# A change to a kernel

A Trainium2 kernel in Tile. Each change is traced through the code before it is run; then its result is given, and at the end why.

## The inputs

From the reference program:

~~~python
D_MODEL = 1024
BATCH = 1
SEQ = 1024
DEPTH = 1
D_INNER = 2 * D_MODEL
D_ATTN = D_INNER // 2
D_SSM = D_INNER - D_ATTN
SB_HEAD_DIM = 64
SB_HEADS = D_ATTN // SB_HEAD_DIM
SSM_HEAD_DIM = 64
SSM_HEADS = D_SSM // SSM_HEAD_DIM
SSM_GROUPS = 2
SSM_STATE = 128
CONV_WIDTH = 4
SSD_CHUNK = 128
Q_BLOCK = 128
NORM_EPS = 1e-6
D_XBC = D_SSM + 2 * SSM_GROUPS * SSM_STATE
D_PROJ = 4 * D_ATTN + D_XBC + SSM_HEADS + D_SSM
DT_MIN = 1e-3
DT_MAX = 1e-1
kernel_name = "hybrid_stickbreak_ssd_layer"
_drawn_inputs = setup_inputs
def setup_inputs(seed: int = 0) -> dict:
    key = jax.random.key(seed)
    ks = jax.random.split(key, 16)
    f = jnp.float32
    nrm = jax.random.normal
    x = nrm(ks[0], (BATCH, SEQ, D_MODEL), f)
    c = nrm(ks[1], (BATCH, D_MODEL), f)
    w_ada = nrm(ks[2], (DEPTH, D_MODEL, 3 * D_MODEL), f) * D_MODEL ** -0.5
    b_ada = 0.02 * nrm(ks[3], (DEPTH, 3 * D_MODEL), f)
    norm_in_gain = 1.0 + 0.1 * nrm(ks[4], (DEPTH, D_MODEL), f)
    w_in = nrm(ks[5], (DEPTH, D_MODEL, D_PROJ), f) * D_MODEL ** -0.5
    conv_w = nrm(ks[6], (DEPTH, CONV_WIDTH, D_XBC), f) * CONV_WIDTH ** -0.5
    conv_b = 0.02 * nrm(ks[7], (DEPTH, D_XBC), f)
    dt0 = jnp.exp(jax.random.uniform(ks[8], (DEPTH, SSM_HEADS), f, math.log(DT_MIN), math.log(DT_MAX)))
    dt_bias = dt0 + jnp.log(-jnp.expm1(-dt0))
    a_log = jnp.log(jax.random.uniform(ks[9], (DEPTH, SSM_HEADS), f, 1.0, 16.0))
    d_skip = 1.0 + 0.1 * nrm(ks[10], (DEPTH, SSM_HEADS), f)
    sb_norm_gain = 1.0 + 0.1 * nrm(ks[11], (DEPTH, D_ATTN), f)
    ssm_norm_gain = 1.0 + 0.1 * nrm(ks[12], (DEPTH, D_SSM), f)
    w_out = nrm(ks[13], (DEPTH, D_INNER, D_MODEL), f) * D_INNER ** -0.5
    norm_f_gain = 1.0 + 0.1 * nrm(ks[14], (D_MODEL,), f)
    return {"x": x, "c": c, "w_ada": w_ada, "b_ada": b_ada, "norm_in_gain": norm_in_gain,
            "w_in": w_in, "conv_w": conv_w, "conv_b": conv_b, "dt_bias": dt_bias,
            "a_log": a_log, "d_skip": d_skip, "sb_norm_gain": sb_norm_gain,
            "ssm_norm_gain": ssm_norm_gain, "w_out": w_out, "norm_f_gain": norm_f_gain}
def setup_inputs(seed=0):
    import zlib
    import numpy as np
    out = dict(_drawn_inputs(seed))
    spreads = {}
    factors = {'conv_b': 7.982, 'd_skip': 4.35}
    for name, (base, spread) in spreads.items():
        noise = np.random.default_rng([zlib.crc32(name.encode()), seed]).standard_normal(out[name].shape)
        drawn = base * np.exp(spread * noise) if base else spread * noise
        out[name] = jnp.asarray(drawn.astype(out[name].dtype))
    for name, factor in factors.items():
        out[name] = (out[name] * factor).astype(out[name].dtype)
    return out
~~~

## The kernel

This version passes the check below. Parts that the changes do not touch are left out, as marked.

~~~python
from contextlib import ExitStack
import concourse.bass as bass
import concourse.tile as tile
from concourse import mybir
from concourse.masks import make_identity
from concourse._compat import with_exitstack
F32 = mybir.dt.float32
F32R = mybir.dt.float32r
AF = mybir.ActivationFunctionType
ALU = mybir.AluOpType
AX = mybir.AxisListType
P = 128
S = 1024
D = 1024
KT = 8
TB = 8
HALF = 512
DP = 6672
EPS = 1e-6
C_Q, C_K, C_V, C_Z, C_XBC, C_DT, C_ZS = 0, 1024, 2048, 3072, 4096, 5632, 5648
@with_exitstack
def hybrid_layer_kernel(
# ... lines 23 to 40 left out
):
    nc = tc.nc
    pinned = [False]
    def K(ins):
        return tc.keep_in_program_order(ins) if pinned[0] else ins
    class Engine:
        def __init__(self, eng):
            self.eng = eng
        def __getattr__(self, name):
            op = getattr(self.eng, name)
            return lambda *args, **kw: K(op(*args, **kw))
    V, A, G, SP = Engine(nc.vector), Engine(nc.scalar), Engine(nc.gpsimd), Engine(nc.sync)
    T = nc.tensor
    cp = ctx.enter_context(tc.tile_pool(name="cp", bufs=1))
    hp = ctx.enter_context(tc.tile_pool(name="hp", bufs=1))
    wp = ctx.enter_context(tc.tile_pool(name="wp", bufs=2))
    sp = ctx.enter_context(tc.tile_pool(name="sp", bufs=2))
    dr = ctx.enter_context(tc.tile_pool(name="dr", bufs=1, space=bass.MemoryType.DRAM))
    pj = ctx.enter_context(tc.tile_pool(name="pj", bufs=2, space=bass.MemoryType.PSUM))
    pz = ctx.enter_context(tc.tile_pool(name="pz", bufs=4, space=bass.MemoryType.PSUM))
    pt = ctx.enter_context(tc.tile_pool(name="pt", bufs=1, space=bass.MemoryType.PSUM))
    pv = ctx.enter_context(tc.tile_pool(name="pv", bufs=1, space=bass.MemoryType.PSUM))
    uid = [0]
    def mk(pool, tag, shape, dtype=F32, bufs=None):
        uid[0] += 1
        kw = {} if bufs is None else {"bufs": bufs}
        return pool.tile(shape, dtype, tag=tag, name=f"{tag}_{uid[0]}", **kw)
    def const(name, shape, dtype=F32):
        return cp.tile(shape, dtype, tag=name, name=name)
    def big(dtype=F32):
        return mk(sp, "big", [P, S], dtype, bufs=8)
    def duo(dtype=F32):
        return mk(sp, "be", [P, 2, S], dtype, bufs=4)
    def bank(pool, tag):
        return mk(pool, tag, [P, HALF])
    rows = mk(sp, "cbm", [P, 2, P], bufs=2)[:, 0, :]
# ... lines 77 to 96 left out
        G.affine_select(out=tri, in_=ones, compare_op=ALU.is_ge, fill=0.0, base=0,
                        pattern=[[1, P]], channel_multiplier=-1)
        tmp4 = mk(sp, "st", [P, 4, P], bufs=2)
        trigt = tmp4[:, 0, :]
        G.affine_select(out=trigt, in_=ones, compare_op=ALU.is_gt, fill=0.0, base=0,
                        pattern=[[-1, P]], channel_multiplier=1)
# ... lines 103 to 124 left out
        cw = const("cw", [P, 60])
# ... lines 126 to 130 left out
    def run(gen):
        for _ in gen:
            pass
    def chain(*gens):
        for g_ in gens:
            yield from g_
    def weave(*parts, until_first=False):
        live = [[g_, tot, 0.0] for g_, tot in parts]
        head = live[0]
        while live if not until_first else head in live:
            it = min(live, key=lambda z: z[2] / z[1])
            try:
                it[2] += next(it[0])
            except StopIteration:
                live.remove(it)
    h_hi, h_lo = [None] * KT, [None] * KT
    def wtile(dtype, tag):
        return mk(wp, tag, [P, 544], dtype, bufs={"raw": 2, "whi": 4, "wlo": 4}[tag])
    def split(raw, n, room=None):
        hi, lo = room or (wtile(F32R, "whi")[:, :n], wtile(F32R, "wlo")[:, :n])
        if pinned[0]:
            V.tensor_copy(hi, raw[:, :n])
        else:
            A.copy(hi, raw[:, :n])
        G.tensor_tensor(lo, raw[:, :n], hi.bitcast(F32), op=ALU.subtract)
        return hi, lo
    def load_f(col, tag="raw"):
        return [load_piece(("f", col, g), tag) for g in range(2)]
    def split_f(halves):
        return [split(raw, HALF) for raw in halves]
    pieces, ready, raws, asked = [], [], [], []
    at = {"split": 0, "wide": 0, "done": 0}
    row = {}
    def load_piece(piece, tag="raw"):
        kind, a, g = piece[0], piece[1], piece[2]
        raw = wtile(F32, tag)
        if kind == "f":
            src = w_in[0][g * HALF:(g + 1) * HALF, a:a + P].rearrange("(k p) f -> p k f", p=P)
            SP.dma_start(raw[:, :HALF].rearrange("p (k f) -> p k f", f=P), src)
        elif kind == "v":
            src = w_in[0][2 * g * P:2 * (g + 1) * P, C_V + a * 256:C_V + (a + 1) * 256]
            SP.dma_start(raw[:, :HALF].rearrange("p (k f) -> p k f", f=256),
                         src.rearrange("(k p) f -> p k f", p=P))
        elif kind == "g":
            SP.dma_start(raw[:, :HALF], w_ada[0][a * P:(a + 1) * P, 2048 + g * HALF:2048 + (g + 1) * HALF])
        elif kind == "b":
            SP.dma_start(raw[0:1, :HALF], b_ada[:, 2048 + g * HALF:2048 + (g + 1) * HALF])
        else:
            src = piece[3][4 * g:4 * g + 4, :, a * P:(a + 1) * P]
            SP.dma_start(raw[:, :HALF].rearrange("p (k t) -> p k t", t=P), src.rearrange("k p t -> p k t"))
        return raw[:, :HALF]
    def load_upto(n):
        while len(raws) < min(len(pieces), n):
            asked.append(clock[0])
            raws.append(load_piece(pieces[len(raws)]))
    def ahead(now=False):
        n = at["split"]
        if n == len(pieces):
            return False
        load_upto(n + 1)
        if clock[0] < asked[n] + 3.5 and not now:
            return False
        kind, a, g = pieces[n][0], pieces[n][1], pieces[n][2]
        raw = raws[n]
        if kind in "gb":
            sl = slice(g * HALF, (g + 1) * HALF)
            if kind == "b":
                gate = row["sum"][0:1, sl]
                V.tensor_tensor(gate, gate, raw[0:1, :], op=ALU.add)
            elif a == 0:
                if g == 0:
                    row["sum"] = mk(sp, "sq", [P, S], bufs=2)
                V.tensor_scalar_mul(row["sum"][:, sl], raw, cact[:, 0:1])
            else:
                V.scalar_tensor_tensor(row["sum"][:, sl], raw, cact[:, a:a + 1], row["sum"][:, sl],
                                       op0=ALU.mult, op1=ALU.add)
        else:
            if at["wide"] - at["done"] == 5:
                return False
            room = [mk(sp, "st", [P, HALF], F32R, bufs=2) for _ in range(2)] if at["wide"] % 5 == 4 else None
            ready.append(split(raw, HALF, room))
            at["wide"] += 1
        at["split"] += 1
        after(2.0, lambda: load_upto(n + 3))
        return True
    def take(n):
        while len(ready) < n:
            assert ahead(True)
        got = ready[:n]
        del ready[:n]
        return got
    def used(n=1):
        at["done"] += n
    def mm_f(ps, wts, k, b):
        ws = slice(k % 4 * P, (k % 4 + 1) * P)
        whi, wlo = wts[k // 4]
        for n, (w, h) in enumerate(((whi, h_hi[k]), (whi, h_lo[k]), (wlo, h_hi[k]))):
            K(T.matmul(ps, w[:, ws], h[:, b * HALF:(b + 1) * HALF],
                       start=(k == 0 and n == 0), stop=(k == KT - 1 and n == 2)))
    def inproj_f(col, evac):
        wts = take(2) if pinned[0] else split_f(load_f(col))
        for b in range(2):
            ps = bank(pj, "pj")
            for k in range(KT):
                mm_f(ps, wts, k, b)
                if pinned[0]:
                    ahead()
                    if b and k % 4 == 3:
                        used()
                yield 0.7
            evac(b, ps)
    def inproj_v(vc, with_dt, v_tiles, dt_raw):
        n = 272 if with_dt else 256
        wts = {}
# ... lines 245 to 250 left out
                raw = wtile(F32, "raw")
# ... lines 252 to 279 left out
    def v_alloc():
        return [mk(sp, "v", [P, S], bufs=3) for _ in range(2)]
# ... lines 282 to 290 left out
    def load_x(i):
        xt[i] = big()
        SP.dma_start(xt[i], x[0, i * P:(i + 1) * P, :])
    def load_ada(k):
        pair = []
        for s in range(2):
# ... lines 297 to 299 left out
            elif n < 8:
                tag = f"h{'hl'[s]}{7 - k}"
                aw = hp.tile([P, 4, 2, P], F32, tag=tag, name=f"aw{n}")
# ... lines 303 to 313 left out
    first = []
# ... lines 315 to 325 left out
    def norm_x(i):
        junk = mk(sp, "om", [P, 1028], bufs=2)
        A.activation(junk[:, :S], xt[i], AF.Square, accum_out=ssq[:, i:i + 1])
        A.activation(rstd[:, i:i + 1], ssq[:, i:i + 1], AF.Sqrt, scale=1.0 / D, bias=eps_t[:, 0:1])
        V.reciprocal(rstd[:, i:i + 1], rstd[:, i:i + 1])
        V.tensor_scalar_mul(xt[i], xt[i], rstd[:, i:i + 1])
# ... lines 332 to 348 left out
    def modulate(k, hb):
        if hb == 0:
            h_hi[k] = hp.tile([P, S], F32R, tag=f"hh{k}", name=f"hh{k}")
            h_lo[k] = hp.tile([P, S], F32R, tag=f"hl{k}", name=f"hl{k}")
        ptt = bank(pt, "pt") if n_mod[0] % 2 else bank(pz, "pz")
# ... lines 354 to 356 left out
        sl = slice(hb * HALF, (hb + 1) * HALF)
        n_mod[0] += 1
        hf = hfs[:, n_mod[0] // 2 % 2, n_mod[0] % 2 * HALF:(n_mod[0] % 2 + 1) * HALF]
        A.activation(hf, ptt, AF.Identity, scale=gsc[:, k:k + 1], bias=shc[:, k:k + 1])
        V.tensor_copy(h_hi[k][:, sl], hf)
        (G if hb else V).tensor_tensor(h_lo[k][:, sl], hf, h_hi[k][:, sl].bitcast(F32), op=ALU.subtract)
    def mm_h(k, hb):
        ws = slice(k * P, (k + 1) * P)
        sl = slice(hb * HALF, (hb + 1) * HALF)
        for n, (w, h) in enumerate(((0, h_hi[k]), (1, h_hi[k]), (0, h_lo[k]))):
            for ps, wt in ((ps_c, first[0]), (ps_b, first[1])):
                K(T.matmul(ps[hb], wt[w][:, ws], h[:, sl],
                         start=(k == 0 and n == 0), stop=(k == KT - 1 and n == 2)))
    WARM = 24
# ... lines 371 to 377 left out
        whi, wlo = mk(sp, "sq", [P, S], F32R, bufs=2), wlos[:, n]
        for g, raw in enumerate(first[n]):
# ... lines 380 to 382 left out
        first[n] = (whi, wlo)
# ... lines 384 to 412 left out
    mm_h(KT - 1, 1)
    tri, trigt, acT, dtb, dcol, cw, aneg = late_consts()
    def conv_in(u, b, ps):
        A.copy(u[:, 3 + b * HALF:3 + (b + 1) * HALF], ps)
    def conv_buf():
        u = mk(sp, "om", [P, 1028], bufs=2)
        G.memset(u[:, 0:3], 0.0)
        return u
    def conv_post(j, u, dst):
        V.tensor_scalar(dst, u[:, 3:3 + S], cw[:, 36 + j:37 + j], cw[:, 48 + j:49 + j],
                        op0=ALU.mult, op1=ALU.add)
        for tap in range(2, -1, -1):
            V.scalar_tensor_tensor(dst, u[:, tap:tap + S], cw[:, 12 * tap + j:12 * tap + j + 1],
                                   dst, op0=ALU.mult, op1=ALU.add)
        th = mk(sp, "th", [P, S], bufs=1)
        A.activation(th, dst, AF.Tanh)
        V.scalar_tensor_tensor(dst, th, 1.0, dst, op0=ALU.add, op1=ALU.mult)
    def conv_tile(j, dst):
        box = []
        def evac(b, ps):
            if b == 0:
                box.append(conv_buf())
            conv_in(box[0], b, ps)
        yield from inproj_f(C_XBC + j * P, evac)
        conv_post(j, box[0], dst)
    u_d = dr.tile([KT, P, S], F32, tag="u_d", name="u_d")
    y_d = dr.tile([KT, P, S], F32, tag="y_d", name="y_d")
    sq_s = mk(sp, "sq", [P, S], bufs=2)
    xs = [None] * 8
    Cg, Bg = [None, None], [None, None]
    Cg[0] = mk(sp, "bc", [P, S], bufs=4)
    Bg[0] = mk(sp, "bc", [P, S], bufs=4)
    for j, ps, dst in ((10, ps_c, Cg[0]), (8, ps_b, Bg[0])):
        u = conv_buf()
        for b in range(2):
            conv_in(u, b, ps[b])
        conv_post(j, u, dst)
    v_cur = v_alloc()
    tmp3 = mk(sp, "st", [P, 4, P], bufs=2)
    dt_raw = tmp3[:, 3, :].rearrange("p (i h) -> p i h", h=16)
    run(inproj_v(0, True, v_cur, dt_raw))
    def xs_tiles(js):
        for j in js:
            xs[j] = big()
            yield from conv_tile(j, xs[j])
    def bc_tiles(g):
        Cg[g] = mk(sp, "bc", [P, S], bufs=4)
        yield from conv_tile(10 + g, Cg[g])
        Bg[g] = mk(sp, "bc", [P, S], bufs=4)
        yield from conv_tile(8 + g, Bg[g])
# ... lines 463 to 469 left out
    V.tensor_tensor(ex, ex, den, op=ALU.mult)
    usq = den
    V.tensor_tensor(usq, ex, ex, op=ALU.mult)
    ser = tmp3[:, 2, :]
    NT = 10
    V.tensor_scalar(ser, usq, 1.0 / (2 * NT + 1), 1.0 / (2 * NT - 1), op0=ALU.mult, op1=ALU.add)
    for n in range(NT - 2, -1, -1):
        V.tensor_tensor(ser, ser, usq, op=ALU.mult)
        V.tensor_scalar_add(ser, ser, 1.0 / (2 * n + 1))
    V.tensor_tensor(ser, ser, ex, op=ALU.mult)
    dt_t = const("dt_t", [P, TB, 16])
    dt_tf = dt_t.rearrange("p i h -> p (i h)")
    V.tensor_scalar(dt_tf, dt_f, 0.0, None, op0=ALU.max)
    V.scalar_tensor_tensor(dt_tf, ser, 2.0, dt_tf, op0=ALU.mult, op1=ALU.add)
    ld = tmp3[:, 1, :].rearrange("p (i h) -> p i h", h=16)
    ldf = ld.rearrange("p i h -> p (i h)")
    V.tensor_tensor(ld, dt_t, aneg.unsqueeze(1).broadcast_to([P, TB, 16]), op=ALU.mult)
    pr = bank(pt, "pt")
    K(T.matmul(pr[:, 0:P], tri, ldf, start=True, stop=True))
    K(T.matmul(pr[:, P:2 * P], trigt, ldf, start=True, stop=True))
    K(T.matmul(pr[:, 2 * P:3 * P], ldf, tri, start=True, stop=True))
    acum = const("acum", [P, TB, 16])
    V.tensor_copy(acum.rearrange("p i h -> p (i h)"), pr[:, 0:P])
    dte = const("dte", [P, TB, 16])
    A.activation(dte.rearrange("p i h -> p (i h)"), pr[:, P:2 * P], AF.Exp)
    V.tensor_copy(acT, pr[:, 2 * P:3 * P])
    acT_d = dr.tile([P, P], F32, tag="acT_d", name="acT_d")
    A.dma_start(acT_d, acT)
    run(xs_tiles(range(0, 4)))
    def ssd_group(g):
        Ct, Bt = Cg[g], Bg[g]
        st = None
        hs = slice(8 * g, 8 * g + 8)
        for ch in range(TB):
            ts_ = slice(ch * P, (ch + 1) * P)
            am = duo().rearrange("p u (h t) -> p u h t", t=P)
            abc, m = am[:, 0], am[:, 1]
            r0 = ch * 16 + 8 * g
            A.dma_start(abc, acT_d[r0:r0 + 8, :].unsqueeze(0).broadcast_to([P, 8, P]))
            for h in range(8):
                V.tensor_scalar(m[:, h, :], abc[:, h, :], acum[:, ch, 8 * g + h:8 * g + h + 1], 0.0,
                                op0=ALU.subtract, op1=ALU.min)
            A.activation(m, m, AF.Exp)
            A.activation(abc, abc, AF.Exp)
            cd = mk(sp, "cdy", [P, 8], bufs=2)
            V.tensor_copy(cd, abc[:, :, P - 1])
            pc = bank(pt, "pt")
            K(T.matmul(pc[:, 0:P], Bt[:, ts_], Ct[:, ts_], start=True, stop=True))
            K(T.transpose(pc[:, P:2 * P], Bt[:, ts_], ident))
            cbm = mk(sp, "cbm", [P, 2, P], bufs=2)
            V.tensor_tensor(cbm[:, 0, :], pc[:, 0:P], tri, op=ALU.mult)
            V.tensor_copy(cbm[:, 1, :], pc[:, P:2 * P])
            V.tensor_tensor(m, m, cbm[:, 0:1, :].broadcast_to([P, 8, P]), op=ALU.mult)
            px = bank(pz, "pz")
            for j in range(4):
                K(T.transpose(px[:, j * P:(j + 1) * P], xs[4 * g + j][:, ts_], ident))
            xd = mk(sp, "sq" if ch % 2 else "v", [P, 2, 8, 64], bufs=2 if ch % 2 else 3)
            V.tensor_tensor(xd[:, 0], px.rearrange("p (h r) -> p h r", r=64),
                            dt_t[:, ch, hs].unsqueeze(2).broadcast_to([P, 8, 64]), op=ALU.mult)
            py = bank(pz, "pz")
            if ch > 0:
                G.tensor_tensor(abc, abc, Ct[:, ts_].unsqueeze(1).broadcast_to([P, 8, P]), op=ALU.mult)
            for j in range(4):
                for e in range(2):
                    h = 2 * j + e
                    po = py[64 * e:64 * e + 64, j * P:(j + 1) * P]
                    K(T.matmul(po, xd[:, 0, h, :], m[:, h, :], start=True, stop=(ch == 0)))
                if ch > 0:
                    for e in range(2):
                        h = 2 * j + e
                        po = py[64 * e:64 * e + 64, j * P:(j + 1) * P]
                        K(T.matmul(po, st[:, h, :], abc[:, h, :], start=False, stop=True))
            for j in range(4):
                jj = 4 * g + j
# ... lines 544 to 559 left out
    def gate_ssm(j):
        box = []
        def evac(b, ps):
            if b == 0:
                box.append(mk(sp, "th", [P, S], bufs=1))
            th, sl = box[0], slice(b * HALF, (b + 1) * HALF)
            A.activation(th[:, sl], ps, AF.Tanh, scale=0.5)
            V.scalar_tensor_tensor(th[:, sl], th[:, sl], 1.0, ps, op0=ALU.add, op1=ALU.mult)
            V.tensor_tensor(xs[j][:, sl], xs[j][:, sl], th[:, sl], op=ALU.mult)
# ... lines 569 to 573 left out
    def gated(j):
        if j == 0:
            A.activation(sq_s, xs[j], AF.Square)
        else:
            sq = mk(sp, "th", [P, S], bufs=1) if pinned[0] else mk(sp, "om", [P, 1028], bufs=2)[:, :S]
            A.activation(sq, xs[j], AF.Square)
            G.tensor_tensor(sq_s, sq_s, sq, op=ALU.add)
        G.tensor_tensor(xs[j], xs[j], cols[:, 100 + j:101 + j].broadcast_to([P, S]), op=ALU.mult)
        if pinned[0]:
            after(6.0, lambda: SP.dma_start(u_d[j], xs[j]))
        else:
            SP.dma_start(u_d[j], xs[j])
    def row_rstd(sq, eps_i, name):
        pr_ = bank(pt, "pt")
        for i in range(TB):
            K(T.matmul(pr_[:, i:i + 1], sq[:, i * P:(i + 1) * P], ones[:, 0:1], start=True, stop=True))
        r = const(name, [P, TB])
        A.activation(r, pr_[:, 0:TB], AF.Sqrt, scale=1.0 / D, bias=eps_t[:, eps_i:eps_i + 1])
        V.reciprocal(r, r)
        return r
# ... lines 594 to 596 left out
    RATE = {"A": 1.1, "V": 0.8}
    def after(delay, fn):
        events.append((clock[0] + delay, fn))
    def pop(q):
        _, fn = late[q].pop(0)
        fn()
    def tick(us):
        clock[0] += us
        for q in "AV":
            credit[q] = credit[q] + us * RATE[q] if late[q] else 0.0
            while late[q] and credit[q] >= 0.0:
                credit[q] -= late[q][0][0]
                pop(q)
        for ev in sorted((e for e in events if e[0] <= clock[0]), key=lambda e: e[0]):
            events.remove(ev)
            ev[1]()
    def flush(q, upto):
        while not upto():
            pop(q)
            credit[q] = min(credit[q], 0.0)
    sq_a_box = []
    def qk(p, box):
        parts = []
        def evac(b, ps):
            if b == 0:
                parts.extend((big(F32R), big(F32R)))
            hi, lo = parts[-2:]
            sl = slice(b * HALF, (b + 1) * HALF)
            A.copy(hi[:, sl], ps)
            V.tensor_tensor(lo[:, sl], ps, hi[:, sl].bitcast(F32), op=ALU.subtract)
        for base in (C_Q, C_K):
            yield from inproj_f(base + p * P, evac)
        box[p] = parts
    zgs = {}
    def zgate_evac(p):
        def evac(b, ps):
            if b == 0:
                zgs[p] = mk(sp, "bc", [P, S], bufs=4)
            zg = zgs[p][:, b * HALF:(b + 1) * HALF]
            A.activation(zg, ps, AF.Sigmoid)
            V.scalar_tensor_tensor(zg, zg, cols[:, 92 + p:93 + p], ps, op0=ALU.mult, op1=ALU.mult)
        return evac
    def zgate(p):
        yield from inproj_f(C_Z + p * P, zgate_evac(p))
    GROUPS = {7: ((7, 0, 512), (7, 512, 512)), 6: ((6, 0, 512), (6, 512, 384)),
              5: ((5, 0, 384), (5, 384, 384)), 4: ((4, 0, 384), (4, 384, 256)),
              3: ((3, 0, 512), (2, 0, 384)), 1: ((1, 0, 256), (0, 0, 128))}
    ROUND = (("v", 2, -1), ("s", 7, 0), ("t", 1, -1), ("t", 0, -1), ("s", 6, 0), ("v", 0, -1), ("s", 5, 0),
             ("t", 7, 0), ("s", 4, 0), ("t", 6, 0), ("v", 6, 0), ("s", 3, 0), ("t", 5, 0), ("t", 4, 0),
             ("v", 4, 0), ("s", 1, 0), ("t", 3, 0), ("t", 2, 0))
    tiles, pav = {}, {}
    seq = {"made": 0, "scanned": [], "weights": set()}
    def scores(p, g):
        qh, ql, kh, kl = box[p]
        flush("A", lambda: not late["A"])
        n_ = seq["made"]
        flush("V", lambda: len(seq["scanned"]) >= n_ - 1)
        seq["made"] += 1
        for i in {i for i, _, _ in GROUPS[g]}:
            if i % 2 == 1:
                tiles[p, i // 2] = [duo(), duo()]
        oms = [mk(sp, "om", [P, 1028], bufs=2), mk(sp, "bc", [P, S], bufs=4)]
        parts = []
        for i, c0, cw_ in GROUPS[g]:
            zs = [bank(pz, "pz") for _ in range(2)]
            mw = max(cw_, 256)
            for n, (a, k_) in enumerate(((qh, kh), (qh, kl), (ql, kh))):
                for e in range(2):
                    r = slice(64 * e, 64 * e + 64)
                    K(T.matmul(zs[e][:, :mw], a[r, i * P:(i + 1) * P], k_[r, c0:c0 + mw],
                               start=(n == 0), stop=(n == 2)))
            parts.append((i, c0, cw_, zs))
        off = {}
        for i, _, _, _ in parts:
            off.setdefault(i, 0 if i == g else 512)
        def sigmoids(i, c0, cw_, z, e):
            W = (i + 1) * P
            last = c0 + cw_ == W
            be, om = tiles[p, i // 2][e][:, i % 2], oms[e][:, off[i] + c0:off[i] + c0 + cw_]
            A.activation(om, z[:, :cw_], AF.Sigmoid, scale=-0.125)
            A.activation(be[:, c0:c0 + cw_ - last], z[:, :cw_ - last], AF.Sigmoid, scale=0.125)
            if last:
                late["V"].append((0.75 + 1.9e-3 * (W - P), lambda: scan(i, e)))
                late["V"].append((0.25 + 0.95e-3 * W, lambda: weights(i, e)))
        def scan(i, e):
            W = (i + 1) * P
            om = oms[e][:, off[i]:off[i] + W]
            diag, rest = om[:, W - P:W][:, ::-1], om[:, 0:W - P][:, ::-1]
            V.tensor_tensor_scan(diag, diag, ident[:, ::-1], 0.0, op0=ALU.mult, op1=ALU.max)
            if i:
                V.tensor_tensor_scan(rest, rest, rest, om[:, W - P:W - P + 1],
                                     op0=ALU.mult, op1=ALU.bypass)
        def weights(i, e):
            W = (i + 1) * P
            be, om = tiles[p, i // 2][e][:, i % 2], oms[e][:, off[i]:off[i] + W]
            V.memset(be[:, W - 1:W], 0.0)
            V.tensor_tensor(be[:, :W - 1], be[:, :W - 1], om[:, 1:W], op=ALU.mult)
            seq["weights"].add((p, i, e))
            if e == 1 and i == parts[-1][0]:
                seq["scanned"].append((p, g))
        for e in range(2):
            for i, c0, cw_, zs in parts:
                cost = 0.3 + 1.6e-3 * cw_
                late["A"].append((cost, lambda i=i, c0=c0, cw_=cw_, z=zs[e], e=e: sigmoids(i, c0, cw_, z, e)))
        tick(1.8)
    bare = [False]
    def turned(p, i):
        for e in range(2):
            if (p, i, e) not in seq["weights"]:
                flush("A", lambda: (p, i, e) in seq["weights"] or not late["A"])
                flush("V", lambda: (p, i, e) in seq["weights"])
            be = tiles[p, i // 2][e][:, i % 2]
            for j0 in range(0, i + 1, 4):
                j1 = min(i + 1, j0 + 4)
                ptt = bank(pj, "pj") if bare[0] and (e + j0 // 4) % 2 else bank(pt, "pt")
                for j in range(j0, j1):
                    K(T.transpose(ptt[:, (j - j0) * P:(j - j0 + 1) * P], be[:, j * P:(j + 1) * P], ident))
                A.copy(be[:, j0 * P:j1 * P], ptt[:, :(j1 - j0) * P])
                tick(0.11 * (j1 - j0))
                fill(0.5 + 0.1 * (j1 - j0))
    def values(p, i0):
        tl, hb, q0 = tiles.pop((p, i0 // 2)), i0 // 4, i0 % 4
        if q0 == 2:
            pav[p] = bank(pv, "pv")
        for j in range(i0 + 2):
            u = int(j > i0)
# ... lines 723 to 726 left out
        if q0 == 2:
            return
        sl = slice(hb * HALF, (hb + 1) * HALF)
        if p == 0 and hb == 1:
            sq_a_box.append(mk(sp, "sq", [P, S], bufs=2))
        sq_a = sq_a_box[0]
        if p == 0:
            A.activation(sq_a[:, sl], pav[p], AF.Square)
        else:
            sq = mk(sp, "th", [P, S], bufs=1)
            A.activation(sq[:, sl], pav[p], AF.Square)
            G.tensor_tensor(sq_a[:, sl], sq_a[:, sl], sq[:, sl], op=ALU.add)
        V.tensor_tensor(zgs[p][:, sl], pav[p], zgs[p][:, sl], op=ALU.mult)
        if hb == 0:
            after(5.0, lambda: SP.dma_start(y_d[p], zgs[p]))
        tick(0.2 * i0 + 0.4)
    def gate_row():
        gate = row["sum"]
        for b in range(2):
            sl = slice(b * HALF, (b + 1) * HALF)
            pg = bank(pj, "pj")
            K(T.matmul(pg, ones, gate[:, sl], start=True, stop=True))
            A.copy(gate[:, sl], pg)
            yield 2.1
    def outproj(w_h, w_l, evac):
        yt = take(2)
        for b in range(2):
            ps = bank(pj, "pj")
            sl = slice(b * HALF, (b + 1) * HALF)
            for k in range(KT):
                if w_l is wo_l and not w_l[k]:
                    need_k[0](k)
                yh, yl = yt[k // 4]
                ks = slice(k % 4 * P, (k % 4 + 1) * P)
                for n, (y, w) in enumerate(((yh, w_h[k]), (yh, w_l[k]), (yl, w_h[k]))):
                    K(T.matmul(ps, y[:, ks], w[:, sl], start=(k == 0 and n == 0), stop=(k == KT - 1 and n == 2)))
                ahead()
                if b and k % 4 == 3:
                    used()
                yield 0.7
            evac(sl, ps)
    t2_d = dr.tile([TB, P, D], F32, tag="t2_d", name="t2_d")
    need_k = []
    wo_h, wo_l = [None] * KT, [None] * KT
    wa_h, wa_l = [None] * KT, [None] * KT
    def turn():
        wts = take(2)
        pss = [bank(pj, "pj") for _ in range(2)]
        for b in range(2):
            for k in range(KT):
                whi = wts[k // 4][0]
                K(T.matmul(pss[b], whi[:, k % 4 * P:(k % 4 + 1) * P], h_lo[k][:, b * HALF:(b + 1) * HALF],
                           start=(k == 0), stop=False))
                if k % 2:
                    ahead()
                if k % 4 == 3:
                    yield 0.93
        raw_w = [None] * KT
        for b in range(2):
            for k in range(KT):
                w2 = wts[k // 4]
                ws = slice(k % 4 * P, (k % 4 + 1) * P)
                for n in range(2):
                    K(T.matmul(pss[b], w2[n][:, ws], h_hi[k][:, b * HALF:(b + 1) * HALF],
                               start=False, stop=(k == KT - 1 and n == 1)))
                ahead()
                if b:
                    wo_h[k] = hp.tile([P, S], F32R, tag=f"hh{k}", name=f"woh{k}")
                    if k % 4 == 3:
                        used()
                else:
                    raw_w[k] = hp.tile([P, S], F32, tag=f"hl{k}", name=f"wor{k}") if k < 7 else big()
                    SP.dma_start(raw_w[k], w_out[0][1024 + k * P:1024 + (k + 1) * P, :])
                yield 0.47
            zgate_evac(7)(b, pss[b])
        def split_k(k):
            if wo_l[k]:
                return
            wo_l[k] = hp.tile([P, S], F32R, tag=f"hl{(k + 7) % 8}", name=f"wol{k}")
            split_wout(raw_w[k], wo_h[k], wo_l[k], (A, G))
        for k in range(KT):
            after(1.0 * k, lambda k=k: split_k(k))
        need_k.append(split_k)
    def split_wout(raw, hi, lo, hi_engs):
        for g, eng in enumerate(hi_engs):
            sl = slice(g * HALF, (g + 1) * HALF)
            (A.copy if eng is A else G.tensor_copy)(hi[:, sl], raw[:, sl])
            V.tensor_tensor(lo[:, sl], raw[:, sl], hi[:, sl].bitcast(F32), op=ALU.subtract)
    def out_ssm():
        x_at = {}
        def load_x2(i):
            x_at[i] = mk(sp, "big", [P, S], bufs=8) if i < 3 else mk(sp, "bc", [P, S], bufs=4)
            SP.dma_start(x_at[i], x[0, i * P:(i + 1) * P, :])
        load_x2(0)
        for i in range(TB):
            t3 = mk(sp, "v", [P, S], bufs=3)
            def evac(sl, ps):
                V.scalar_tensor_tensor(t3[:, sl], ps, rstds["s"][:, i:i + 1], row["sum"][:, sl],
                                       op0=ALU.mult, op1=ALU.mult)
            yield from outproj(wo_h, wo_l, evac)
            t2 = x_at.pop(i)
            G.tensor_tensor(t2, t2, t3, op=ALU.add)
            after(6.0, lambda t2=t2, i=i: SP.dma_start(t2_d[i], t2))
            if i + 1 < TB:
                load_x2(i + 1)
    box, vs = {}, {0: v_cur[0], 1: v_cur[1]}
    rstds = {}
    def v_next(p):
        tl = v_alloc()
        vs[p], vs[p + 1] = tl
        yield from inproj_v(p // 2, False, tl, None)
    def rows_s():
        rstds["s"] = row_rstd(sq_s, 1, "r_s")
        yield 0.9
    SIDES = (("z0", "g4", "g5", "g6", "g7", "q1"), ("z1", "q2", "r", "v2"), ("z2", "q3", "z3"), ("q4", "v4"),
             ("z4", "q5", "z5"), ("q6", "v6"), ("z6", "G", "q7", "t7"), ("o",))
    COST = {"z": 11.2, "g": 11.2, "q": 22.4, "r": 0.9, "v": 22.4, "t": 11.3, "G": 4.2, "o": 56.0}
    gates = [("g", k, g) for k in range(KT) for g in range(2)] + [("b", 0, 0), ("b", 0, 1)]
    gens, totals = [], []
    for p, side in enumerate(SIDES):
        todo = []
        for job in side:
            what, n = job[0], int(job[1:] or 0)
            todo.append({"z": lambda n=n: zgate(n), "g": lambda n=n: gate_ssm(n), "q": lambda n=n: qk(n, box),
                         "r": rows_s, "v": lambda n=n: v_next(n), "t": turn, "G": gate_row,
                         "o": out_ssm}[what])
            starts = {"z": [C_Z + n * P], "t": [C_Z + n * P], "g": [C_ZS + n * P],
# ... lines 854 to 861 left out
        if p == 5:
            pieces += gates
        gens.append(todo)
        totals.append(sum(COST[job[0]] for job in side))
    pieces += [("y", i, g, u_d) for i in range(TB) for g in range(2)]
    pieces += [("y", i, g, y_d) for i in range(TB) for g in range(2)]
    weave((ssd_group(0), 27.0), (chain(bc_tiles(1), xs_tiles(range(4, 8))), 62.0))
    weave((ssd_group(1), 27.0), (chain(*[gate_ssm(j) for j in range(4)], qk(0, box)), 63.0))
    load_upto(2)
    ahead(True), ahead(True)
    pinned[0] = True
    def side_all():
        for p, todo in enumerate(gens):
            for job in todo:
                for cost in job():
                    yield p, cost / totals[p], cost
    side = side_all()
    done, upto = [0.0], [0.1]
    def side_step():
        p, share, cost = next(side)
        done[0] = max(done[0], p) + share
        tick(cost)
    def count(what, i):
        if what == "s":
            return 4.0
        if what == "v":
            return 0.0
        return 2 * sum(0.5 + 0.1 * (min(i + 1, j0 + 4) - j0) for j0 in range(0, i + 1, 4))
    PER_PAIR = sum(count(what, i) for what, i, _ in ROUND)
    raw_a = [None] * KT
    def load_a(k, raw):
        raw_a[k] = raw
        SP.dma_start(raw, w_out[0][k * P:(k + 1) * P, :])
    def split_a(k, lo):
        wa_l[k] = lo()
        split_wout(raw_a[k], wa_h[k], wa_l[k], (A, A))
    def front():
        for k in range(4):
            load_a(k, big())
        for k in range(4):
            wa_h[k] = big(F32R)
            after(6.0 + 2.0 * k, lambda k=k: split_a(k, lambda: big(F32R) if k else mk(sp, "bc", [P, S], F32R, bufs=4)))
    def back(k):
        raw, hi = duo(), duo(F32R)
        wa_h[k], wa_h[k + 1] = hi[:, 0], hi[:, 1]
        lo = []
        def place(n):
            if k == 4:
                return mk(sp, "bc", [P, S], F32R, bufs=4) if n else big(F32R)
            if not lo:
                lo.append(duo(F32R))
            return lo[0][:, n]
        for n in range(2):
            after(2.0, lambda n=n: load_a(k + n, raw[:, n]))
            after(8.0 + 2.0 * n, lambda n=n: split_a(k + n, lambda: place(n)))
    def fill(share):
        upto[0] += share / PER_PAIR
        while done[0] < (min(upto[0], 7.0 - 1e-6) if bare[0] else upto[0]):
            side_step()
    for p in range(9):
        for what, i, before in ROUND:
            if not 0 <= p + before < 8:
                continue
            if what == "v":
                values(p + before, i)
            elif what == "t":
                turned(p + before, i)
            else:
                while p not in box:
                    side_step()
                scores(p, i)
                if (p, i) == (7, 7):
                    bare[0] = False
                    upto[0] = 7.0
                fill(4.0)
            if (p, what, i) == (6, "s", 1):
                while done[0] < 7.0 - 1e-6:
                    side_step()
                bare[0] = True
            if (p, what, i) == (7, "s", 1):
                front()
            if p == 8 and what == "v":
                back(4 if i else 6)
    def more(us):
        left = us
        for _, _, cost in side:
            tick(cost)
            left -= cost
            if left <= 0:
                return
    more(8.0)
    r_a = row_rstd(sq_a_box[0], 0, "r_a")
    gf_b = mk(sp, "v", [P, S], bufs=3)
    after(4.0, lambda: SP.dma_start(gf_b, norm_f_gain.unsqueeze(0).broadcast_to([P, D])))
    more(1e9)
    fs = const("fs", [P, TB])
    def load_t2(i):
        t2 = mk(sp, "om", [P, 1028], bufs=2)[:, :S]
        SP.dma_start(t2, t2_d[i])
        return t2
    def run_ticking(gen):
        for cost in gen:
            tick(cost)
    t2s = {0: load_t2(0)}
    for i in range(TB):
        t2 = t2s[i]
        r = mk(sp, "v", [P, S], bufs=3)
        sq = mk(sp, "th", [P, S], bufs=1)
        fi = fs[:, i:i + 1]
        if i < TB - 1:
            t2s[i + 1] = load_t2(i + 1)
            def evac(sl, ps):
                V.scalar_tensor_tensor(r[:, sl], ps, r_a[:, i:i + 1], row["sum"][:, sl],
                                       op0=ALU.mult, op1=ALU.mult)
                V.tensor_tensor(r[:, sl], r[:, sl], t2[:, sl], op=ALU.add)
            run_ticking(outproj(wa_h, wa_l, evac))
            def finish(r=r, sq=sq, fi=fi, i=i):
                V.reciprocal(fi, fi)
                V.scalar_tensor_tensor(r, r, fi, gf_b, op0=ALU.mult, op1=ALU.mult)
                after(3.0, lambda: SP.dma_start(out[0, i * P:(i + 1) * P, :], r))
            A.activation(sq, r, AF.Square, accum_out=fi)
            A.activation(fi, fi, AF.Sqrt, scale=1.0 / D, bias=eps_t[:, 0:1])
            after(3.0, finish)
            continue
        part = const("part", [P, 3])
        yt = take(2)
        cuts = ((0, 512), (512, 768), (768, 1024))
        for n, (c0, c1) in enumerate(cuts):
            ps = bank(pj, "pj")
            for k in range(KT):
                yh, yl = yt[k // 4]
                ks = slice(k % 4 * P, (k % 4 + 1) * P)
                for m, (y, w) in enumerate(((yh, wa_h[k]), (yh, wa_l[k]), (yl, wa_h[k]))):
                    K(T.matmul(ps[:, :c1 - c0], y[:, ks], w[:, c0:c1],
                               start=(k == 0 and m == 0), stop=(k == KT - 1 and m == 2)))
                tick(0.7)
            sl = slice(c0, c1)
            V.scalar_tensor_tensor(r[:, sl], ps[:, :c1 - c0], r_a[:, i:i + 1], row["sum"][:, sl],
                                   op0=ALU.mult, op1=ALU.mult)
            V.tensor_tensor(r[:, sl], r[:, sl], t2[:, sl], op=ALU.add)
            A.activation(sq[:, sl], r[:, sl], AF.Square, accum_out=part[:, n:n + 1])
            if n == 0:
                V.tensor_tensor(r[:, sl], r[:, sl], gf_b[:, sl], op=ALU.mult)
            if n == 1:
                V.tensor_tensor(part[:, 0:1], part[:, 0:1], part[:, 1:2], op=ALU.add)
        V.tensor_tensor(fi, part[:, 0:1], part[:, 2:3], op=ALU.add)
        A.activation(fi, fi, AF.Sqrt, scale=1.0 / D, bias=eps_t[:, 0:1])
# ... lines 1009 to 1014 left out
_INS = ["x", "c", "w_ada", "b_ada", "norm_in_gain", "w_in", "conv_w", "conv_b", "dt_bias", "a_log",
        "d_skip", "sb_norm_gain", "ssm_norm_gain", "w_out", "norm_f_gain"]
_OUTS = [((1, S, D), "float32")]
def kernel(**inputs):
# ... lines 1019 to 1025 left out
    for name in _INS:
        a = _np.ascontiguousarray(inputs[name])
        arrays[f"in_{name}_dram"] = a
        args.append(nc.dram_tensor(f"in_{name}_dram", a.shape, _mybir.dt.from_np(a.dtype), kind="ExternalInput").ap())
    for i, (shape, dtype) in enumerate(_OUTS):
        dt = _mybir.dt.from_np(_np.dtype(dtype))
        args.append(nc.dram_tensor(f"out_{i}_dram", shape, dt, kind="ExternalOutput").ap())
# ... lines 1033 to 1038 left out
~~~

## The check

Each version is built for the chip and then run in the instruction-level simulator with its race detector on. The run must end, and the outputs must be finite and agree with the reference within bounds. A version can fail by a data race, a semaphore race, a deadlock, NaN or inf, wrong values, a read of memory that it has not written, or a refusal by the build. The simulator fills memory that was never written with NaN and refuses most reads of bytes that still belong to an earlier tile. Tile gives a tile its slot at its first write; tiles of one tag take their slots in the order in which the code first writes them, while other ready work may be reordered; a deadlock over slots is found when the kernel is built.

## Change 1, to the kernel above

~~~diff
--- before.py
+++ after.py
@@ -160,7 +160,7 @@
         return [split(raw, HALF) for raw in halves]
     pieces, ready, raws, asked = [], [], [], []
     at = {"split": 0, "wide": 0, "done": 0}
-    row = {}
+    row, stored = {}, set()
     def load_piece(piece, tag="raw"):
         kind, a, g = piece[0], piece[1], piece[2]
         raw = wtile(F32, tag)
@@ -176,6 +176,7 @@
         elif kind == "b":
             SP.dma_start(raw[0:1, :HALF], b_ada[:, 2048 + g * HALF:2048 + (g + 1) * HALF])
         else:
+            assert piece[3] is u_d or stored == set(range(8))
             src = piece[3][4 * g:4 * g + 4, :, a * P:(a + 1) * P]
             SP.dma_start(raw[:, :HALF].rearrange("p (k t) -> p k t", t=P), src.rearrange("k p t -> p k t"))
         return raw[:, :HALF]
@@ -419,8 +420,7 @@
         G.memset(u[:, 0:3], 0.0)
         return u
     def conv_post(j, u, dst):
-        V.tensor_scalar(dst, u[:, 3:3 + S], cw[:, 36 + j:37 + j], cw[:, 48 + j:49 + j],
-                        op0=ALU.mult, op1=ALU.add)
+        A.activation(dst, u[:, 3:3 + S], AF.Identity, scale=cw[:, 36 + j:37 + j], bias=cw[:, 48 + j:49 + j])
         for tap in range(2, -1, -1):
             V.scalar_tensor_tensor(dst, u[:, tap:tap + S], cw[:, 12 * tap + j:12 * tap + j + 1],
                                    dst, op0=ALU.mult, op1=ALU.add)
@@ -507,9 +507,9 @@
             r0 = ch * 16 + 8 * g
             A.dma_start(abc, acT_d[r0:r0 + 8, :].unsqueeze(0).broadcast_to([P, 8, P]))
             for h in range(8):
-                V.tensor_scalar(m[:, h, :], abc[:, h, :], acum[:, ch, 8 * g + h:8 * g + h + 1], 0.0,
-                                op0=ALU.subtract, op1=ALU.min)
-            A.activation(m, m, AF.Exp)
+                A.activation(m[:, h, :], abc[:, h, :], AF.Relu, scale=-1.0,
+                             bias=acum[:, ch, 8 * g + h:8 * g + h + 1])
+            A.activation(m, m, AF.Exp, scale=-1.0)
             A.activation(abc, abc, AF.Exp)
             cd = mk(sp, "cdy", [P, 8], bufs=2)
             V.tensor_copy(cd, abc[:, :, P - 1])
@@ -699,7 +699,6 @@
                 cost = 0.3 + 1.6e-3 * cw_
                 late["A"].append((cost, lambda i=i, c0=c0, cw_=cw_, z=zs[e], e=e: sigmoids(i, c0, cw_, z, e)))
         tick(1.8)
-    bare = [False]
     def turned(p, i):
         for e in range(2):
             if (p, i, e) not in seq["weights"]:
@@ -708,7 +707,7 @@
             be = tiles[p, i // 2][e][:, i % 2]
             for j0 in range(0, i + 1, 4):
                 j1 = min(i + 1, j0 + 4)
-                ptt = bank(pj, "pj") if bare[0] and (e + j0 // 4) % 2 else bank(pt, "pt")
+                ptt = bank(pt, "pt")
                 for j in range(j0, j1):
                     K(T.transpose(ptt[:, (j - j0) * P:(j - j0 + 1) * P], be[:, j * P:(j + 1) * P], ident))
                 A.copy(be[:, j0 * P:j1 * P], ptt[:, :(j1 - j0) * P])
@@ -738,7 +737,7 @@
             G.tensor_tensor(sq_a[:, sl], sq_a[:, sl], sq[:, sl], op=ALU.add)
         V.tensor_tensor(zgs[p][:, sl], pav[p], zgs[p][:, sl], op=ALU.mult)
         if hb == 0:
-            after(5.0, lambda: SP.dma_start(y_d[p], zgs[p]))
+            after(3.0, lambda: (SP.dma_start(y_d[p], zgs[p]), stored.add(p)))
         tick(0.2 * i0 + 0.4)
     def gate_row():
         gate = row["sum"]
@@ -748,87 +747,93 @@
             K(T.matmul(pg, ones, gate[:, sl], start=True, stop=True))
             A.copy(gate[:, sl], pg)
             yield 2.1
-    def outproj(w_h, w_l, evac):
+    def outproj(w_h, w_l, evac, first=None):
         yt = take(2)
         for b in range(2):
-            ps = bank(pj, "pj")
+            ps = first if first is not None and b == 0 else bank(pj, "pj")
             sl = slice(b * HALF, (b + 1) * HALF)
             for k in range(KT):
-                if w_l is wo_l and not w_l[k]:
-                    need_k[0](k)
                 yh, yl = yt[k // 4]
                 ks = slice(k % 4 * P, (k % 4 + 1) * P)
-                for n, (y, w) in enumerate(((yh, w_h[k]), (yh, w_l[k]), (yl, w_h[k]))):
-                    K(T.matmul(ps, y[:, ks], w[:, sl], start=(k == 0 and n == 0), stop=(k == KT - 1 and n == 2)))
+                for n, (y, w) in enumerate(((yh, w_h), (yh, w_l), (yl, w_h))):
+                    K(T.matmul(ps, y[:, ks], w(k, b), start=(k == 0 and n == 0), stop=(k == KT - 1 and n == 2)))
                 ahead()
                 if b and k % 4 == 3:
                     used()
                 yield 0.7
             evac(sl, ps)
     t2_d = dr.tile([TB, P, D], F32, tag="t2_d", name="t2_d")
-    need_k = []
-    wo_h, wo_l = [None] * KT, [None] * KT
+    wo_h, wo_l = [None] * KT, {}
     wa_h, wa_l = [None] * KT, [None] * KT
     def turn():
         wts = take(2)
         pss = [bank(pj, "pj") for _ in range(2)]
-        for b in range(2):
-            for k in range(KT):
-                whi = wts[k // 4][0]
-                K(T.matmul(pss[b], whi[:, k % 4 * P:(k % 4 + 1) * P], h_lo[k][:, b * HALF:(b + 1) * HALF],
-                           start=(k == 0), stop=False))
-                if k % 2:
-                    ahead()
+        RATE["V"] = 0.35
+        raw = {}
+        for k in range(KT):
+            for b in range(2):
+                K(T.matmul(pss[b], wts[k // 4][0][:, k % 4 * P:(k % 4 + 1) * P],
+                           h_lo[k][:, b * HALF:(b + 1) * HALF], start=(k == 0), stop=False))
+            g, q = k // 4, k % 4
+            t = hp.tile([P, 2, HALF], F32, tag=f"hl{k}", name=f"wor{k}")
+            for u in range(2):
+                raw[2 * q + u, g] = t[:, u]
+                r0 = 1024 + (2 * q + u) * P
+                SP.dma_start(t[:, u], w_out[0][r0:r0 + P, g * HALF:(g + 1) * HALF])
+            ahead()
+            yield 0.47
+        def split_w(k, g, hi_eng, lo_eng):
+            hi = wo_h[k][:, g * HALF:(g + 1) * HALF]
+            if k % 2 == 0:
+                wo_l[k // 2, g] = (hp.tile([P, 2, HALF], F32R, tag=f"hl{k // 2}", name=f"wol{k}") if g else
+                                   mk(sp, "big", [P, 2, HALF], F32R, bufs=8))
+            lo = wo_l[k // 2, g][:, k % 2]
+            (A.copy if hi_eng is A else G.tensor_copy)(hi, raw[k, g])
+            lo_eng.tensor_tensor(lo, raw[k, g], hi.bitcast(F32), op=ALU.subtract)
+        for k, b in [(k, b) for k in range(6) for b in range(2)] + [(6, 0), (7, 0), (6, 1), (7, 1)]:
+            for n in range(2):
+                K(T.matmul(pss[b], wts[k // 4][n][:, k % 4 * P:(k % 4 + 1) * P],
+                           h_hi[k][:, b * HALF:(b + 1) * HALF], start=False, stop=(k == KT - 1 and n == 1)))
+            ahead()
+            if b:
+                wo_h[k] = hp.tile([P, S], F32R, tag=f"hh{k}", name=f"woh{k}")
+                split_w(k, 0, A, V)
                 if k % 4 == 3:
-                    yield 0.93
-        raw_w = [None] * KT
-        for b in range(2):
-            for k in range(KT):
-                w2 = wts[k // 4]
-                ws = slice(k % 4 * P, (k % 4 + 1) * P)
-                for n in range(2):
-                    K(T.matmul(pss[b], w2[n][:, ws], h_hi[k][:, b * HALF:(b + 1) * HALF],
-                               start=False, stop=(k == KT - 1 and n == 1)))
-                ahead()
-                if b:
-                    wo_h[k] = hp.tile([P, S], F32R, tag=f"hh{k}", name=f"woh{k}")
-                    if k % 4 == 3:
-                        used()
-                else:
-                    raw_w[k] = hp.tile([P, S], F32, tag=f"hl{k}", name=f"wor{k}") if k < 7 else big()
-                    SP.dma_start(raw_w[k], w_out[0][1024 + k * P:1024 + (k + 1) * P, :])
-                yield 0.47
-            zgate_evac(7)(b, pss[b])
-        def split_k(k):
-            if wo_l[k]:
-                return
-            wo_l[k] = hp.tile([P, S], F32R, tag=f"hl{(k + 7) % 8}", name=f"wol{k}")
-            split_wout(raw_w[k], wo_h[k], wo_l[k], (A, G))
+                    used()
+            yield 0.47
+            if k == KT - 1:
+                zgate_evac(7)(b, pss[b])
+        RATE["V"] = 0.8
         for k in range(KT):
-            after(1.0 * k, lambda k=k: split_k(k))
-        need_k.append(split_k)
-    def split_wout(raw, hi, lo, hi_engs):
-        for g, eng in enumerate(hi_engs):
+            after(0.8 * k, lambda k=k: split_w(k, 1, G if k % 2 else A, V if k % 2 else G))
+    def split_wout(raw, hi, lo):
+        for g in range(2):
             sl = slice(g * HALF, (g + 1) * HALF)
-            (A.copy if eng is A else G.tensor_copy)(hi[:, sl], raw[:, sl])
+            A.copy(hi[:, sl], raw[:, sl])
             V.tensor_tensor(lo[:, sl], raw[:, sl], hi[:, sl].bitcast(F32), op=ALU.subtract)
+    def hl_tile(n, name, dtype):
+        return hp.tile([P, S], dtype, tag=f"hl{n}", name=name)
     def out_ssm():
         x_at = {}
         def load_x2(i):
-            x_at[i] = mk(sp, "big", [P, S], bufs=8) if i < 3 else mk(sp, "bc", [P, S], bufs=4)
+            x_at[i] = hl_tile(4 + i % 2, f"x{i}", F32) if i < 2 else mk(sp, "v", [P, S], bufs=3)
             SP.dma_start(x_at[i], x[0, i * P:(i + 1) * P, :])
-        load_x2(0)
         for i in range(TB):
-            t3 = mk(sp, "v", [P, S], bufs=3)
+            t3 = []
             def evac(sl, ps):
-                V.scalar_tensor_tensor(t3[:, sl], ps, rstds["s"][:, i:i + 1], row["sum"][:, sl],
+                if not t3:
+                    t3.append(mk(sp, "v", [P, S], bufs=3))
+                V.scalar_tensor_tensor(t3[0][:, sl], ps, rstds["s"][:, i:i + 1], row["sum"][:, sl],
                                        op0=ALU.mult, op1=ALU.mult)
-            yield from outproj(wo_h, wo_l, evac)
+            yield from outproj(lambda k, b: wo_h[k][:, b * HALF:(b + 1) * HALF],
+                               lambda k, b: wo_l[k // 2, b][:, k % 2], evac, None if i else bank(pz, "pz"))
+            if not x_at:
+                load_x2(i)
             t2 = x_at.pop(i)
-            G.tensor_tensor(t2, t2, t3, op=ALU.add)
+            G.tensor_tensor(t2, t2, t3[0], op=ALU.add)
             after(6.0, lambda t2=t2, i=i: SP.dma_start(t2_d[i], t2))
             if i + 1 < TB:
-                load_x2(i + 1)
+                after(8.0, lambda i=i: load_x2(i + 1))
     box, vs = {}, {0: v_cur[0], 1: v_cur[1]}
     rstds = {}
     def v_next(p):
@@ -840,7 +845,7 @@
         yield 0.9
     SIDES = (("z0", "g4", "g5", "g6", "g7", "q1"), ("z1", "q2", "r", "v2"), ("z2", "q3", "z3"), ("q4", "v4"),
              ("z4", "q5", "z5"), ("q6", "v6"), ("z6", "G", "q7", "t7"), ("o",))
-    COST = {"z": 11.2, "g": 11.2, "q": 22.4, "r": 0.9, "v": 22.4, "t": 11.3, "G": 4.2, "o": 56.0}
+    COST = {"z": 11.2, "g": 11.2, "q": 22.4, "r": 0.9, "v": 22.4, "t": 11.3, "G": 4.2, "o": 36.0}
     gates = [("g", k, g) for k in range(KT) for g in range(2)] + [("b", 0, 0), ("b", 0, 1)]
     gens, totals = [], []
     for p, side in enumerate(SIDES):
@@ -894,20 +899,20 @@
         SP.dma_start(raw, w_out[0][k * P:(k + 1) * P, :])
     def split_a(k, lo):
         wa_l[k] = lo()
-        split_wout(raw_a[k], wa_h[k], wa_l[k], (A, A))
+        split_wout(raw_a[k], wa_h[k], wa_l[k])
     def front():
         for k in range(4):
-            load_a(k, big())
-        for k in range(4):
+            load_a(k, hl_tile(4 + k, f"war{k}", F32))
             wa_h[k] = big(F32R)
-            after(6.0 + 2.0 * k, lambda k=k: split_a(k, lambda: big(F32R) if k else mk(sp, "bc", [P, S], F32R, bufs=4)))
+            after(6.0 + 2.0 * k, lambda k=k: split_a(k, lambda: hl_tile(3 + k, f"wal{k}", F32R) if k else
+                                                     mk(sp, "bc", [P, S], F32R, bufs=4)))
     def back(k):
         raw, hi = duo(), duo(F32R)
         wa_h[k], wa_h[k + 1] = hi[:, 0], hi[:, 1]
         lo = []
         def place(n):
             if k == 4:
-                return mk(sp, "bc", [P, S], F32R, bufs=4) if n else big(F32R)
+                return mk(sp, "bc", [P, S], F32R, bufs=4) if n else hl_tile(7, "wal4", F32R)
             if not lo:
                 lo.append(duo(F32R))
             return lo[0][:, n]
@@ -916,7 +921,7 @@
             after(8.0 + 2.0 * n, lambda n=n: split_a(k + n, lambda: place(n)))
     def fill(share):
         upto[0] += share / PER_PAIR
-        while done[0] < (min(upto[0], 7.0 - 1e-6) if bare[0] else upto[0]):
+        while done[0] < upto[0]:
             side_step()
     for p in range(9):
         for what, i, before in ROUND:
@@ -930,14 +935,11 @@
                 while p not in box:
                     side_step()
                 scores(p, i)
-                if (p, i) == (7, 7):
-                    bare[0] = False
-                    upto[0] = 7.0
                 fill(4.0)
             if (p, what, i) == (6, "s", 1):
-                while done[0] < 7.0 - 1e-6:
+                while done[0] < 7.0 + 5.6 / totals[7]:
                     side_step()
-                bare[0] = True
+                upto[0] = done[0]
             if (p, what, i) == (7, "s", 1):
                 front()
             if p == 8 and what == "v":
@@ -974,7 +976,8 @@
                 V.scalar_tensor_tensor(r[:, sl], ps, r_a[:, i:i + 1], row["sum"][:, sl],
                                        op0=ALU.mult, op1=ALU.mult)
                 V.tensor_tensor(r[:, sl], r[:, sl], t2[:, sl], op=ALU.add)
-            run_ticking(outproj(wa_h, wa_l, evac))
+            run_ticking(outproj(lambda k, b: wa_h[k][:, b * HALF:(b + 1) * HALF],
+                                lambda k, b: wa_l[k][:, b * HALF:(b + 1) * HALF], evac))
             def finish(r=r, sq=sq, fi=fi, i=i):
                 V.reciprocal(fi, fi)
                 V.scalar_tensor_tensor(r, r, fi, gf_b, op0=ALU.mult, op1=ALU.mult)
~~~

### Trace

**Step 1, the diff in order.**
- `stored` set: a build-time assert before any load from `y_d`.
- `conv_post`: the first tap moves from `V.tensor_scalar` to ACT Identity. Tags om, big, bc.
- `ssd_group`: subtract/min becomes ACT Relu, then Exp with scale -1. Tag be.
- `bare` is dropped; `turned` uses only the pt bank.
- The `y_d` store goes out after 3.0 instead of 5.0.
- `outproj` takes callables, plus an optional first bank from pz.
- `turn`: loops reordered, raw w_out halves in hl0..7, low parts in four big tiles (half 0) and hl0..3 (half 1).
- `out_ssm`: x in hl4, hl5, then v; `t3` is made in `evac`.
- `COST["o"]` is 36.
- `front`/`back`: four raw and four low parts of the attention half go to hl4..7.
- Main loop: the forced advance is now to `7.0 + 5.6 / totals[7]`.

**Step 2, new ACT arithmetic.** Is `exp(-relu(acum - abc))` the old value? `relu(a-b) = -min(b-a, 0)`, so yes. Bias is a [128,1] slice of `acum`. The Trainium skill's ScalarE page gives `func(scale * in + bias)` with per-partition pointer operands, so both ACT forms are legal. `dst` is written by ACT before the tap loop reads it, a dependency seen through the tile. Same values.

**Step 3, raw halves in `turn`.** For k=0, `wor0` on hl0 holds `raw[0,0]`, `raw[1,0]`; k=3 holds rows 6, 7 of half 0; k=4 is g=1, rows 0, 1; k=7 is rows 6, 7 of half 1. All 16 keys exist. Each hl{k} is replaced after both b have read `h_lo[k]`, and t7 is the last in-projection. `wo_h[k]` replaces hh{k} at (k,1), after both reads of `h_hi[k]`, also in the tail (6,0),(7,0),(6,1),(7,1). Starts fall at k=0 of the low pass, stops at k=7, n=1, and each evacuation follows its own stop. `used()` at (3,1) and (7,1) follows the last read of each weight pair.

**Step 4, big slots: does a low tile need a slot freed only later?** `box[6]` and `box[7]` hold all eight. PER_PAIR is 24+1.4+1.2+3.6+3.4+3.2+3.0+1.8+1.6 = 43.2. Before `scores(6, 1)`, `upto` is 0.1 + 292.4/43.2 = 6.8685. Side 6 totals 49.1, and z6, G, q7 take 37.8, so `turn` has had about 4.85 us: eleven steps of 0.47. Step 10 is (0,1), so `split_w(0, 0, A, V)` writes a big tile on V before `scores(6, 1)`, the last reader of `box[6]`, is issued. V therefore stalls for PE.

Is there a cycle back? PE needs only `values(6, 4)` and four pz banks first. Those banks are freed by group 3's sigmoids on ACT, which write an om slot last used by group 5 (its weights were already issued, since `turned(6, 5)` flushes them). The transposes for t5 and t4 and their weights also precede this last fill. `values(6, 4)` adds V work after the stall, but PE awaits none of it; the left-out lines 723 to 726 are not judged. PE proceeds, `box[6]` frees four slots, and V resumes. A stall, no cycle.

**Step 5, half 1 of w_out.** Events are queued when `turn` resumes, at 0.8k. The read `wo_l[k // 2, 1]` for k=j is in out_ssm step 9+j, after 0.7(8+j) us; 5.6+0.7j exceeds 0.8j for j up to 7. Key and data precede the read. The tile hl{k//2} replaces raw rows 2q, 2q+1 of half 0, which were split inside `turn`.

**Step 6, the pz bank.** It is first written after `scores(6, 1)` took four banks. That group's sigmoids cost 2.43 at rate 1.1, and `tick(1.8)` plus about 4.5 us of filling issues them. Its evacuation comes after eight steps, at the latest in the next fill, before `scores(7, 7)`. `turned` on pt alone needs one bank at a time, each emptied by `A.copy`.

**Step 7, v slots.** `vs[6]`, `vs[7]` and t3(0) fill three at first; `vs[6]` goes after `values(6, 0)`. x2 is the first x in v, far later. In the steady state t3(i+1) is written at 5.6 us, when t3(i) is free by the G add; x(i+1) is requested at 8.0, after the 6.0 store of x(i), and one outproj lasts 11.2, so the pop finds its key. For i=0, `if not x_at: load_x2(i)` supplies it. `gf_b` takes the slot `vs[7]` leaves.

**Step 8, hl4..7 in front/back.** x0 and x1 are stored by about 28 us of out_ssm; `front` comes at about 42. wal1 on hl4 follows `split_a(0)`, wal2 and wal3 likewise. Can wal4 on hl7 be asked for before `split_a(3)` has read war3? That would block V on a later V instruction. `split_a(3)` is at F+12; `split_a(4)` at B+8. Between F and B lie t3 and t2: ticks 2×0.44 + 2×0.33 = 1.54. Side steps go from ceil(36/0.7)=52 to ceil(38.83/0.7)=56, so 2.8 more. B-F is at least 4.34 and `split_a(4)` falls at F+12.34 or later. `tick` sorts events by time, so war3 is read first, by 0.34 us.

**Step 9, remaining big, bc and duo.** Four low tiles plus four `wa_h` (after `box[7]`'s last read in `scores(7, 1)`) make eight. bc holds zgs7, wal0, wal5 and finished om tiles. The duo sequence is unaltered.

**Step 10, the assert.** A `y_d` load needs the split of u_d piece 14, then 2 us. `at["wide"] - at["done"] == 5` forbids that split before done reaches 10, at out_ssm step 80. The main loop ends near step 67 (8 + ceil(41/0.7)); `stored.add(7)` fires 3 us after `values(7, 0)`, near step 72. Earlier pairs were added long before. The assert holds by several steps.

**Step 11, leftovers.** No use of `bare` or `need_k` remains. The `split_wout` call in `split_a` fits the new signature. The last block indexes `wa_h` directly, still lists of full rows.

**Step 12, weighing.** No fault was found. The riskiest new accesses are wal4 on hl7, closed by `after(8.0 + 2.0 * n, ...)` against `after(6.0 + 2.0 * k, ...)` with the 4.34 us between, and the early big write, which PE can release. The forecast is that the version passes, with a slot deadlock as the main remaining risk.

Verdict before the run: it passes the check (chance of passing: 82 in 100).

### Result

The version passed the check.

## Why change 1 passed

A near version deadlocked:

~~~text
DeadlockException: Deadlock detected!
Tile war1_9075 (needed by I-9076, InstDMACopy from kernel.py::51) is waiting for a slot of tag 'hl5' of pool 'hp' (bufs=1); all of that tag's slots are held by x3_9012.
Tile pj_1407_9285 (needed by I-9286, InstMatmult from kernel.py::759) is waiting for a slot of tag 'pj' of pool 'pj' (bufs=2); all of that tag's slots are held by pj_1386_9143, pj_1398_9217.
If the tiles on a line above must be live at the same time, raise bufs= for their tag or give some of them another tag.
  line 1036, in kernel: with _tile.TileContext(nc, schedule_with_timeline_sim=True) as tc:
~~~

From that version to this one:

~~~diff
--- before.py
+++ after.py
@@ -817,5 +817,5 @@
         x_at = {}
         def load_x2(i):
-            x_at[i] = hl_tile(4 + i % 2, f"x{i}", F32) if i < 4 else mk(sp, "v", [P, S], bufs=3)
+            x_at[i] = hl_tile(4 + i % 2, f"x{i}", F32) if i < 2 else mk(sp, "v", [P, S], bufs=3)
             SP.dma_start(x_at[i], x[0, i * P:(i + 1) * P, :])
         for i in range(TB):
~~~

The change reuses hl4 to hl7, each a single slot of pool `hp`, first for raw w_out rows, then hl4 and hl5 alone for x tiles in `out_ssm`, then for the `war` and `wal` tiles of `front` and `back`. The easiest break is an x tile still holding hl4 or hl5 when `front` asks for it. The line that keeps it right is `hl_tile(4 + i % 2, f"x{i}", F32) if i < 2 else mk(sp, "v", [P, S], bufs=3)`: only x0 and x1 sit there. Both are stored 6 us after their block, before `front`.

The near version had `i < 4`, so x2 and x3 also took hl4 and hl5. Its message says `war1_9075`, a DMA, waits for 'hl5' held by `x3_9012`. The release of x3 needs the add into it and its store. That add needs `t3` of block 3, so PE work of `outproj`. The store is an SP DMA queued by `after(6.0, ...)`, while `load_a` puts `war1` on the same SP queue inside `front`, ahead of it: `front` comes near 42 us of `out_ssm`, and block 3 ends only at 4 × 11.2 = 44.8 us. The second line, a matmul waiting for a 'pj' bank, is likely a consequence: an out-projection that waits for banks whose evacuation cannot proceed. The exact chain between the two lines is not printed.

On a chip. No chip run of this version is shown, and a pass in the simulator leaves that open.

The trace in hindsight. The forecast was right. Step 8 decided it: x0 and x1 leave hl4 and hl5 before `front`, which is the line that separates the two versions; it dated `front` near 42 us against about 28. Its order of war3 before wal4 on hl7 rests on estimated ticks; the pass is consistent with it. Step 4's release of the early big tile by PE is also settled by the build, though it leaned on left-out lines of `values`. That step 10's assert holds is settled too, since the build ran it; the margin in steps is not shown.

To carry over. When a change gives one-slot tags to several successive uses, check for each new tile that the last access of the former holder, its delayed store included, is issued before the new tile's first write.
